# A change to a kernel

A Trainium2 kernel in raw Bass. Each change is traced through the code before it is run; then its result is given, and at the end why.

## The inputs

From the reference program:

~~~python
D_MODEL = 1024
BATCH = 1
SEQ = 256
DEPTH = 1
DEC_BATCH = 1
DEC_SEQ = 1024
PAST_LEN = 256
GRID_W = 64
EPS = 1e-6
D_HY = 512
HY_SHORT = 3
N_BANDS = 8
FILT_EMB = 1 + 2 * N_BANDS
FILT_HID = 64
DECAY_SLOW = -math.log(1e-2) / 1.5
DECAY_FAST = -math.log(1e-2) / 0.3
D_FN = 512
N_FN_GROUPS = 4
FN_GROUP = D_FN // N_FN_GROUPS
D_RG = 1024
N_RG_BLOCKS = 8
RG_BLOCK = D_RG // N_RG_BLOCKS
RG_CONV = 4
RG_C = 8.0
D_FF = -(-8 * D_MODEL // (3 * 256)) * 256
D_IN = 3 * D_HY + D_FN + 2 * D_RG + 3 * D_MODEL
SPLITS = (3 * D_HY, 3 * D_HY + D_FN, 3 * D_HY + D_FN + D_RG, 3 * D_HY + D_FN + 2 * D_RG)
kernel_name = 'hybrid_hyena_fnet_rglru_prefix_step'
_drawn_inputs = setup_inputs
def setup_inputs(seed: int = 0) -> dict:
    key = jax.random.key(seed)
    ks = iter(jax.random.split(key, 48))
    def nrm(shape, scale):
        return jax.random.normal(next(ks), shape, jnp.float32) * scale
    D = D_MODEL
    lam_u = jax.random.uniform(next(ks), (DEPTH, 2, D_RG), jnp.float32, 0.9, 0.999)
    return {
        'x_prompt': nrm((BATCH, SEQ, D), 1.0),
        'x_sample': nrm((DEC_BATCH, DEC_SEQ, D), 1.0),
        'c': nrm((DEC_BATCH, D), 1.0),
        'state_rglru': nrm((DEC_BATCH, DEPTH, 2, D_RG), 0.5),
        'c_ctx': nrm((D,), 1.0),
        'norm1_g': 1.0 + nrm((DEPTH, D), 0.02),
        'norm2_g': 1.0 + nrm((DEPTH, D), 0.02),
        'w_ada': nrm((DEPTH, D, 6 * D), 0.5 * D ** -0.5),
        'b_ada': nrm((DEPTH, 6 * D), 0.01),
        'w_in': nrm((DEPTH, D, D_IN), D ** -0.5),
        'hy_conv_w': nrm((DEPTH, HY_SHORT, 3 * D_HY), HY_SHORT ** -0.5),
        'hy_conv_b': nrm((DEPTH, 3 * D_HY), 0.01),
        'hy_f_w1': nrm((DEPTH, FILT_EMB, FILT_HID), FILT_EMB ** -0.5),
        'hy_f_b1': nrm((DEPTH, FILT_HID), 0.1),
        'hy_f_w2': nrm((DEPTH, FILT_HID, FILT_HID), FILT_HID ** -0.5),
        'hy_f_b2': nrm((DEPTH, FILT_HID), 0.1),
        'hy_f_w3': nrm((DEPTH, FILT_HID, 4 * D_HY), FILT_HID ** -0.5),
        'hy_f_freq': 1.0 + nrm((DEPTH, FILT_HID), 0.1),
        'hy_bias': nrm((DEPTH, 2, D_HY), 0.1),
        'w_a': nrm((DEPTH, D_HY, D), D_HY ** -0.5),
        'w_b': nrm((DEPTH, D_FN, D), D_FN ** -0.5),
        'rg_conv_w': nrm((DEPTH, RG_CONV, D_RG), RG_CONV ** -0.5),
        'rg_conv_b': nrm((DEPTH, D_RG), 0.01),
        'rg_wr': nrm((DEPTH, 2, N_RG_BLOCKS, RG_BLOCK, RG_BLOCK), RG_BLOCK ** -0.5),
        'rg_br': nrm((DEPTH, 2, D_RG), 0.01),
        'rg_wi': nrm((DEPTH, 2, N_RG_BLOCKS, RG_BLOCK, RG_BLOCK), RG_BLOCK ** -0.5),
        'rg_bi': nrm((DEPTH, 2, D_RG), 0.01),
        'rg_lam': jnp.log(lam_u) - jnp.log1p(-lam_u),
        'w_c': nrm((DEPTH, D_RG, D), D_RG ** -0.5),
        'w_o': nrm((DEPTH, D, D), D ** -0.5),
        'w_gu': nrm((DEPTH, D, 2 * D_FF), D ** -0.5),
        'w_down': nrm((DEPTH, D_FF, D), D_FF ** -0.5),
        'final_g': 1.0 + nrm((D,), 0.02),
    }
def setup_inputs(seed=0):
    import zlib
    import numpy as np
    out = dict(_drawn_inputs(seed))
    spreads = {}
    factors = {'state_rglru': 8.0,
     'norm1_g': 3.687,
     'norm2_g': 8.0,
     'rg_br': 29.325,
     'rg_bi': 26.166,
     'final_g': 7.554,
     'rg_conv_b': 6.258}
    for name, (base, spread) in spreads.items():
        noise = np.random.default_rng([zlib.crc32(name.encode()), seed]).standard_normal(out[name].shape)
        drawn = base * np.exp(spread * noise) if base else spread * noise
        out[name] = __import__('jax').numpy.asarray(drawn.astype(out[name].dtype))
    for name, factor in factors.items():
        out[name] = (out[name] * factor).astype(out[name].dtype)
    return out
~~~

## The kernel

This version passes the check below. Parts that the changes do not touch are left out, as marked.

~~~python
import math
from contextlib import ExitStack
import numpy as np
import concourse.bass as bass
from concourse import mybir
F32 = mybir.dt.float32
F32R = mybir.dt.float32r
ALU = mybir.AluOpType
ACT = mybir.ActivationFunctionType
AX_X = mybir.AxisListType.X
P = 128
D = 1024
KD = D // P
LAT, CTX = 1024, 256
T = LAT + CTX
NL, NC = LAT // P, CTX // P
NT = NL + NC
# ... lines 18 to 20 left out
CH = D_HY // P
# ... lines 22 to 26 left out
FILT_EMB, FILT_HID = 17, 64
FH = 9 + 3
PAD_LAT, PAD_CTX, PAD_T = 2, 2 + LAT + 2, 2 + LAT + 2 + CTX + 2
HALF_GROUPS = 24
ADA_FIRST = 8
FIRST_MIX = 3
MIX_BANKS = 5
V_N1, V_N2, V_FG, V_BADA = 0, KD, 2 * KD, 3 * KD
V_HY = V_BADA + 48
V_LAM = V_HY + 64
V_ALL = V_LAM + 2 * KD
# ... lines 38 to 142 left out
class Chain:
    def __init__(self, eng, sem):
        self.eng, self.sem, self.n = eng, sem, 0
# ... lines 146 to 155 left out
    def restart(self):
        self.settle()
        if self.n:
            self.eng.sem_clear(self.sem)
        self.n = 0
# ... lines 161 to 173 left out
class MixUnits:
    def __init__(self, base, units):
        self.base, self.units = list(base), units
    def uses(self, b):
        return len([j for j in range(self.units) if j % MIX_BANKS == b])
    def bank(self, j):
        return j % MIX_BANKS
    def nth(self, it, j):
        b = j % MIX_BANKS
        return it * self.uses(b) + (self.base[b] + j // MIX_BANKS)
    def after(self, passes):
        return [self.base[b] + passes * self.uses(b) for b in range(MIX_BANKS)]
def places(buf, width, first=0):
    def at(a, b=None, step=1):
# ... lines 188 to 193 left out
def spectrum_places(buf):
    def at(name):
# ... lines 196 to 199 left out
    return at
def inverse_places(buf):
    def at(name, a=None, b=None):
# ... lines 203 to 210 left out
    return at
# ... lines 212 to 215 left out
def build_program(nc, dr):
    ctx = ExitStack()
    with ctx:
        def sem(name):
            return ctx.enter_context(nc.semaphore(name))
        def sb(stack, name, shape, dt=F32):
            return stack.enter_context(nc.sbuf_tensor(name, shape, dt))
# ... lines 223 to 227 left out
        vec = sb(ctx, "vec", [P, V_ALL])
        mod = sb(ctx, "mod", [P, 48, 2])
# ... lines 230 to 234 left out
        sp_w = sb(ctx, "sp_w", [P, 6, 2 * KD])
        sp_pos = sb(ctx, "sp_pos", [P, 2 * KD])
        sp_neg = sb(ctx, "sp_neg", [P, 2 * KD])
        cvec = sb(ctx, "cvec", [P, KD, 2])
        csilu = sb(ctx, "csilu", [P, KD, 2])
# ... lines 240 to 248 stand in the diff
        sq0 = sb(st, "sq0", [P, T])
        y0 = sb(st, "y0", [P, T])
        rstd0 = sb(st, "rstd0", [P, T])
# ... lines 252 to 258 stand in the diff
        st.close()
        st = ExitStack()
        hin = sb(st, "hin", [P, PAD_T])
        hout = sb(st, "hout", [P, T])
        decay = sb(st, "decay", [P, NT, P])
        w3 = sb(st, "w3", [FILT_HID, 2 * P])
        taps = sb(st, "taps", [P, NT, 2, P])
        tsum = sb(st, "tsum", [P, NT, P])
        kstage = sb(st, "kstage", [P, 2 * FH, P])
        f_a = sb(st, "f_a", [P, 20, P])
        f_t = sb(st, "f_t", [P, 12, P])
# ... lines 270 to 272 left out
        fwd_l1 = fwd
        st = ExitStack()
# ... lines 275 to 283 left out
        st = ExitStack()
        fn_ch = sb(st, "fn_ch", [P, 4, P])
        fn_t = sb(st, "fn_t", [P, NT, 2, P])
        fn_u = sb(st, "fn_u", [P, NT, P])
        fn_a = sb(st, "fn_a", [P, 20, P])
        fn_tmp = sb(st, "fn_tmp", [P, 12, P])
        fn_c = sb(st, "fn_c", [P, NT, 2, P])
        fn_y = sb(st, "fn_y", [P, T])
        st.close()
        fwd_stack.close()
        st = ExitStack()
# ... lines 295 to 299 left out
        ztok = sb(st, "ztok", [P, FH, P])
        hy_a = sb(st, "hy_a", [P, 2 * FH, P])
        hy_z = sb(st, "hy_z", [P, 2 * FH, P])
# ... lines 303 to 308 left out
        st = ExitStack()
# ... lines 310 to 316 left out
        st = ExitStack()
# ... lines 318 to 321 left out
        st = ExitStack()
# ... lines 323 to 330 left out
        vec_in, consts_in, filt_in, cvec_in = sem("vec_in"), sem("consts_in"), sem("filt_in"), sem("cvec_in")
        x_loaded = [sem(f"x_loaded{k}") for k in range(KD)]
        ada_in = [sem(f"ada_in{s}") for s in range(2)]
        raw_in = [sem(f"raw_in{s}") for s in range(2)]
        hpack_in, decay_in, w3_in = sem("hpack_in"), sem("decay_in"), sem("w3_in")
# ... lines 336 to 353 left out
        ada_row_ready, mod_ready = sem("ada_row_ready"), sem("mod_ready")
# ... lines 355 to 357 left out
        taps_ready, taps_sq, ss_ready, norm_root, fa_ready, k_ready = (
            sem("taps_ready"), sem("taps_sq"), sem("ss_ready"), sem("norm_root"), sem("fa_ready"), sem("k_ready"))
# ... lines 360 to 370 left out
            sem("m_split"), sem("x1_ready"), sem("sq1_ready"))
        ms2_ready, h2_32, h2_hi, h2_ready = sem("ms2_ready"), sem("h2_32"), sem("h2_hi"), sem("h2_ready")
        f_done = [sem(f"f_done{b}") for b in range(8)]
        f_free = [sem(f"f_free{b}") for b in range(8)]
# ... lines 375 to 382 stand in the diff
        u_end = MixUnits(u_out.after(1), 3)
        def mix(b):
            return ps[FIRST_MIX + b]
        block = ctx.enter_context(nc.Block())
        stream = dr["weights"]
        @block.sync
        def _(sp):
            def load_tile(t, slot):
                sp.dma_start(w_raw[slot][:], stream[t]).then_inc(raw_in[slot], 16)
            def load_ahead(t, slot):
# ... lines 393 to 399 stand in the diff
            sp.dma_start(ident[:], dr["ident"]).then_inc(consts_in, 16)
            sp.dma_start(vec[:], dr["vec"]).then_inc(vec_in, 16)
            for g in range(2):
                sp.dma_start(ada_w[g][:], dr["w_ada"][g]).then_inc(ada_in[g], 16)
            for k in range(5):
                sp.dma_start(x_in[:, k, :], dr["x"][k]).then_inc(x_loaded[k], 16)
# ... lines 406 to 433 stand in the diff
            def l2_pass(n, slot, last):
                if not last:
                    sp.wait_ge(zc_ready, n)
                    sp.dma_start(rpack[1 - slot][:], dr["rpack"][n + 1]).then_inc(rpack_in[1 - slot], 16)
                load_ahead(L2_TILE0 + 2 * n, 0)
                load_ahead(L2_TILE0 + 1 + 2 * n, 1)
                sp.wait_ge(zc_ready, n + 1)
                sp.dma_start(dr["zc_s"][n], r_b[0][:]).then_inc(zc_stored, 16)
            with sp.Fori(0, 3) as m:
# ... lines 443 to 450 left out
            with sp.Fori(0, CH) as c:
# ... lines 452 to 457 left out
            sp.dma_start(ident3[:], dr["ident"]).then_inc(hy_const_in, 16)
            sp.dma_start(inv[:], dr["inv"]).then_inc(hy_const_in, 16)
            with sp.Fori(0, CH) as c:
# ... lines 461 to 464 left out
                for order in range(2):
# ... lines 466 to 468 left out
                    for g in range(3):
                        j = 3 * order + g
                        load_ahead(t + j, j % 2)
# ... lines 472 to 521 left out
        def _(pool):
# ... lines 523 to 526 left out
            def split(t, slot, hi, lo):
                pool.wait_ge(raw_in[slot % 2], t * 8 + (16 - 8 * (slot % 2)))
                nc.gpsimd.tensor_tensor(hi[:], w_raw[slot % 2][:], zero_col[:].to_broadcast([P, D]),
                                        ALU.add).then_inc(pool_step, 1)
                pool.wait_ge(pool_step, t + 1)
                nc.gpsimd.tensor_tensor(lo[:], w_raw[slot % 2][:], hi[:].bitcast(F32),
                                        ALU.subtract).then_inc(split_done, 1)
            with pool.Fori(0, OUT_TILE0 // 2 + 1) as m:
# ... lines 535 to 545 left out
            with pool.Fori(1, FFN_STEPS) as s:
# ... lines 547 to 552 left out
        def _(pe):
            mm = nc.tensor.matmul
            def split_product(out, w_pair, x_pair, first, last):
                mm(out, w_pair[0], x_pair[0], start=first, stop=False)
                mm(out, w_pair[0], x_pair[1], start=False, stop=False)
                return mm(out, w_pair[1], x_pair[0], start=False, stop=last)
            def projection(use, ws, xs, cols):
                for b, (a, e, _) in enumerate(PIECES):
                    pe.wait_ge(proj_free[b], use)
                    for k, (w, x) in enumerate(zip(ws, xs)):
# ... lines 563 to 566 left out
            def projection_tile(t, slot):
                pe.wait_ge(split_done, t + 1)
                projection(t + 1, [(w_hi[slot], w_lo[slot])] * KD, h_pairs,
                           [slice(k * P, k * P + P) for k in range(KD)])
            def mix_unit(units, it, j):
# ... lines 572 to 589 stand in the diff
            for j, (a, e, _) in enumerate(PIECES):
                out, done = mix_unit(u_setup, 0, j)
                mm(out[0:FILT_HID, 0:e - a], f_w1[:, :], feats[:, a:e], start=True, stop=True).then_inc(done, 1)
            for j, (a, e, _) in enumerate(PIECES):
                out, done = mix_unit(u_setup, 0, 3 + j)
                pe.wait_ge(sin_ready, j + 1)
                mm(out[0:FILT_HID, 0:e - a], f_w2[:, :], h1f[:, a:e], start=True, stop=True).then_inc(done, 1)
# ... lines 597 to 604 stand in the diff
                sq = (sq0, y0)[k % 2]
                for b, (a, e, _) in enumerate(PIECES):
                    ins = mm(ps[b][:, 0:e - a], ones[:], sq[:, a:e], start=k == 0, stop=k == KD - 1,
                             skip_group_check=True)
                    if k == KD - 1:
# ... lines 610 to 612 left out
            def fwd_unit(units, it, j, block_j, imag, a_buf, mats):
                out, done = mix_unit(units, it, j)
                for s in range(4):
                    q = 4 * block_j + s
                    o = out[:, s * P:(s + 1) * P]
                    re, im = a_buf[:, q, :], a_buf[:, IMAG_AT[q], :] if HAS_IMAG[q] else None
                    terms = [(0, re), (1, im)] if not imag else [(2, re), (0, im)]
                    terms = [x for x in terms if x[1] is not None]
                    for n, (m, part) in enumerate(terms):
                        ins = mm(o, mats[:, q, m, :], part, start=n == 0, stop=n == len(terms) - 1)
# ... lines 623 to 651 stand in the diff
                    projection_tile(2 * n + L2_TILE0, 0)
                    projection_tile(2 * n + (L2_TILE0 + 1), 1)
                    pe.wait_ge(xr_ready, n + 1)
                    pe.wait_ge(rpack_in[s], 16 * m + 16)
                    for j in range(12):
                        out, done = mix_unit(u2, n, j)
                        a, e, _ = PIECES[j % 3]
                        mm(out[:, 0:e - a], rpack[s][:, (j // 3) * P:(j // 3 + 1) * P], xr[:, a:e],
                           start=True, stop=True).then_inc(done, 1)
            pe.wait_ge(fn_const_in, 32)
            with pe.Fori(0, CH) as c:
                pe.wait_ge(fna_ready, c + 1)
                for j in range(5):
                    out, done = mix_unit(u_fn, c, j)
                    for s in range(2):
# ... lines 667 to 675 left out
                        for n, (place, m) in enumerate(terms):
                            ins = mm(o, fn_a[:, place, :], fn_ch[:, m:m + 2, :], start=n == 0,
                                     stop=n == len(terms) - 1)
                    ins.then_inc(done, 1)
                for j in range(5):
                    pe.wait_ge(mix_free[u_fn.bank(j)], u_fn.nth(c, j) + 1)
                for j in range(3):
                    out, done = mix_unit(u_fn, c, 5 + j)
                    for f in range(4 * j, min(4 * j + 4, NT)):
                        for part in range(2):
                            ins = mm(out[:, (f % 4) * P:(f % 4 + 1) * P], fn_c[:, f, part, :],
                                     fn_t[:, f, part, :], start=part == 0, stop=part == 1)
                    ins.then_inc(done, 1)
            pe.wait_ge(hy_const_in, 48)
            with pe.Fori(0, CH) as c:
                for order in range(2):
                    j0 = 14 * order
                    t = 6 * c + (L3_TILE0 + 3 * order)
                    slot = 3 * order % 2
# ... lines 695 to 698 left out
                    for j in range(3):
                        out, done = mix_unit(u3, c, j0 + j)
# ... lines 701 to 703 left out
                        ins.then_inc(done, 1)
# ... lines 705 to 710 left out
                    for j in range(5):
                        out, done = mix_unit(u3, c, j0 + 9 + j)
# ... lines 713 to 722 left out
                        ins.then_inc(done, 1)
# ... lines 724 to 767 left out
            for b in range(MIX_BANKS):
                pe.wait_ge(mix_free[b], u_out.after(1)[b])
            with pe.Fori(0, FFN_STEPS) as s:
# ... lines 771 to 784 left out
                for p, (a, e, _) in enumerate(PIECES):
# ... lines 786 to 797 left out
            for k in range(KD):
                pe.wait_ge(sq3_ready, k + 1)
                for b, (a, e, _) in enumerate(PIECES):
                    ins = mm(ps[b][:, 0:e - a], ones[:], (sq_n, y_n)[k % 2][:, a:e], start=k == 0,
# ... lines 802 to 804 left out
        def _(act):
            own = Chain(act, act_step)
            fn = nc.scalar.activation
            def take_mix(units, it, j):
                b = units.bank(j)
                act.wait_ge(mix_done[b], units.nth(it, j) + 1)
                return mix(b), mix_free[b]
            def mix_taken(units, it, j):
                act.wait_ge(mix_free[units.bank(j)], units.nth(it, j) + 1)
# ... lines 814 to 817 left out
            fn(csilu[:], cvec[:], ACT.Silu).then_inc(csilu_set, 1)
            for j in range(6):
                a, e, _ = PIECES[j % 3]
                act.wait_ge(arg_ready, j + 1)
                fn((h1f if j < 3 else h2f[:, :])[:, a:e], arg[:, a:e], ACT.Sin).then_inc(sin_ready, 1)
            act.wait_ge(sp_ready, 1)
            fn(sp_w[:, 2, :], sp_w[:, 1, :], ACT.Exp).then_inc(sp_e, 1)
            act.wait_ge(sp_ready, 2)
# ... lines 826 to 834 stand in the diff
                act.sem_inc(ada_row_ready, 1)
            for k in range(KD):
                act.wait_ge(x_loaded[k], 16)
                if k >= 2:
                    act.wait_ge(ms_ready, k - 1)
                fn((sq0, y0)[k % 2][:], x_in[:, k, :], ACT.Square).then_inc(sq_ready, 1)
            act.wait_ge(consts_set, 3)
            for b, (a, e, _) in enumerate(PIECES):
                src, free = take_proj(0, b)
                fn(rstd0[:, a:e], src[:, 0:e - a], ACT.Sqrt, bias=eps[:, 0:1], scale=1.0 / D).then_inc(free, 1)
            for k in range(KD):
                act.wait_ge(h32_ready, k + 1)
                fn(h_hi[:, k, :], x_in[:, k, :], ACT.Copy).then_inc(hi_ready, 1)
            own.restart()
            act.wait_ge(hin_zero, 1)
            def into_padded(use, dst):
                for b, (a, e, seq) in enumerate(PIECES):
# ... lines 852 to 876 stand in the diff
                    n = 2 * m + s
                    act.wait_ge(xr_ready, n)
                    into_padded(2 * n + (L2_TILE0 + 1), rin)
                    act.wait_ge(zc_ready, n)
                    for b, (a, e, _) in enumerate(PIECES):
                        src, free = take_proj(2 * n + (L2_TILE0 + 2), b)
                        fn(g_ry[:, a:e], src[:, 0:e - a], ACT.Gelu_apprx_tanh).then_inc(free, 1)
                    act.wait_ge(zc_stored, 16 * n)
                    for j in range(12):
                        d, which = j // 6, j // 3 % 2
                        a, e, _ = PIECES[j % 3]
                        src, free = take_mix(u2, n, j)
                        bias = (R_BR, R_BI)[which] + d
                        fn((r_b, i_b)[which][d][:, a:e], src[:, 0:e - a], ACT.Sigmoid,
                           bias=rpack[s][:, bias:bias + 1]).then_inc(free, 1)
                    for d in range(2):
                        for j in range(3):
                            mix_taken(u2, n, 6 * d + j)
                        own.add(fn(a_b[d][:], r_b[d][:], ACT.Exp, scale=sp_neg[:, bass.ds(2 * n + d, 1)]))
                        own.add(fn(t_b[d][:], r_b[d][:], ACT.Tanh, scale=sp_pos[:, bass.ds(2 * n + d, 1)]))
                        own.settle()
                        fn(r_b[d][:], a_b[d][:], ACT.Square).then_inc(a2_ready, 1)
                    for d in range(2):
                        act.wait_ge(m2_ready, 2 * n + (d + 1))
                        fn(r_b[d][:], r_b[d][:], ACT.Sqrt).then_inc(root_ready, 1)
                    own.restart()
            with act.Fori(0, CH) as c:
                for j in range(5):
                    src, free = take_mix(u_fn, c, j)
                    fn(fn_c[:, 2 * j:2 * j + 2, :, :].rearrange("p a b c -> p (a b c)"), src[:, 0:512],
                       ACT.Copy).then_inc(free, 1)
                act.wait_ge(zb_stored, 16 * c)
                for j in range(3):
                    src, free = take_mix(u_fn, c, 5 + j)
                    if j < 2:
                        dst = fn_y[:, 0:LAT].rearrange("p (f k) -> p k f", k=NL)[:, 4 * j:4 * j + 4, :]
                        src = src[:, 0:512].rearrange("p (k f) -> p k f", k=4)
                    else:
                        for q in range(2):
                            act.wait_ge(mix_free[u_fn.bank(5 + q)], u_fn.nth(c, 5 + q) + 1)
                        dst = fn_y[:, LAT:T].rearrange("p (f k) -> p k f", k=NC)
                        src = src[:, 0:256].rearrange("p (k f) -> p k f", k=2)
                    fn(dst, src, ACT.Copy).then_inc(free, 1)
            with act.Fori(0, CH) as c:
                for order in range(2):
                    j0 = 14 * order
                    def gate(g):
                        n = 3 * order + g
                        act.wait_ge(gate_stored, 96 * c + 16 * n)
                        for b, (a, e, _) in enumerate(PIECES):
                            src, free = take_proj(6 * c + (L3_TILE0 + 1 + n), b)
                            fn(g_st[:, a:e], src[:, 0:e - a], ACT.Sigmoid).then_inc(free, 1)
                    for j in range(3):
                        src, free = take_mix(u3, c, j0 + j)
                        w = min(4, NT - 4 * j)
                        fn(ztok[:, 4 * j:4 * j + w, :].rearrange("p a c -> p (a c)"), src[:, 0:w * P],
                           ACT.Copy).then_inc(free, 1)
                    gate(0)
                    for j in range(6):
                        src, free = take_mix(u3, c, j0 + 3 + j)
                        fn(hy_z[:, 4 * j:4 * j + 4, :].rearrange("p a c -> p (a c)"), src[:],
                           ACT.Copy).then_inc(free, 1)
                    gate(1)
                    for j in range(5):
                        src, free = take_mix(u3, c, j0 + 9 + j)
                        fn(hy_z[:, 4 * j:4 * j + 4, :].rearrange("p a c -> p (a c)"), src[:],
                           ACT.Copy).then_inc(free, 1)
                    gate(2)
            use0 = OUT_TILE0 + 1
            for n in range(16):
# ... lines 947 to 950 left out
                dst = h_hi[:, n % 12, :] if n % 12 < 8 else z2_hi[:, n - 8, :]
                fn(dst, zraw[:], ACT.Copy).then_inc(zhi_ready, 1)
            for b in range(3):
                act.wait_ge(proj_done[b], use0 + 16)
            for m in range(KD):
                act.wait_ge(side_used, KD + m + 1)
                fn(h_hi[:, 4 + m, :] if m < 4 else z2_hi[:, m - 4, :], x1[:, m, :],
                   ACT.Copy).then_inc(mhi_ready, 1)
            for k in range(KD):
# ... lines 960 to 963 left out
                fn(sq_o[:], x1[:, k, :], ACT.Square).then_inc(sq1_ready, 1)
            for b, (a, e, _) in enumerate(PIECES):
                src, free = take_mix(u_out, 0, b)
                fn(rstd[:, a:e], src[:, 0:e - a], ACT.Sqrt, bias=eps[:, 0:1], scale=1.0 / D).then_inc(free, 1)
            for k in range(KD):
                act.wait_ge(h2_32, k + 1)
                fn(h_hi[:, k, :], (y_n, sq_n)[k % 2][:], ACT.Copy).then_inc(h2_hi, 1)
            def up_bank(n):
                return (2 * n + 1) % 4, (2 * n + 1) // 4
            def ffn_step(s, first):
                for n in range(7):
                    if n < 6:
# ... lines 976 to 982 left out
                        fn(sil[n % 2][:, 0:e - a], ps[b][:, 0:e - a], ACT.Silu).then_inc(f_free[b], 1)
                    if n >= 1:
# ... lines 985 to 991 left out
                        fn(act_hi[:, q // 3, a:e], a32[q % 2][:, 0:e - a], ACT.Copy).then_inc(ahi_ready, 1)
# ... lines 993 to 995 left out
            for k in range(KD):
# ... lines 997 to 1002 left out
                fn((sq_n, y_n)[k % 2][:], x1[:, k, :], ACT.Square).then_inc(sq3_ready, 1)
# ... lines 1004 to 1007 left out
            act.sem_inc(rstd_ready, 1)
        @block.vector
        def _(dve):
            own = Chain(dve, dve_step)
            bf = Butterfly(dve, own)
            tt, ts, stt = nc.vector.tensor_tensor, nc.vector.tensor_scalar, nc.vector.scalar_tensor_tensor
            def take_mix(units, it, j):
                b = units.bank(j)
                dve.wait_ge(mix_done[b], units.nth(it, j) + 1)
                return mix(b), mix_free[b]
            def mix_taken(units, it, j):
                dve.wait_ge(mix_free[units.bank(j)], units.nth(it, j) + 1)
# ... lines 1020 to 1022 left out
            dve.wait_ge(filt_in, 64)
            for j in range(6):
                a, e, _ = PIECES[j % 3]
                src, free = take_mix(u_setup, 0, j)
# ... lines 1027 to 1030 left out
                ts(x, src[0:FILT_HID, 0:e - a], f_vec[:, layer:layer + 1], f_vec[:, 2:3], ALU.add,
                   ALU.mult).then_inc(free, 1)
                dve.wait_ge(free, u_setup.nth(0, j) + 1)
# ... lines 1034 to 1039 left out
            lam = vec[:, V_LAM:V_LAM + 16]
            w = [sp_w[:, n, :] for n in range(6)]
            own(ts(w[0], lam, -1.0, None, ALU.mult))
            own(tt(w[1], lam, w[0], ALU.min))
            own(ts(w[0], w[0], 0.0, None, ALU.max))
            dve.sem_inc(sp_ready, 1)
            dve.wait_ge(sp_e, 1)
            own(ts(w[3], w[2], 1.0, None, ALU.add))
            dve.sem_inc(sp_ready, 1)
            own(ts(w[5], w[3], 1.0, None, ALU.subtract))
            own(ts(sp_pos[:], w[5], 0.0, None, ALU.is_equal))
            own(tt(w[5], w[5], sp_pos[:], ALU.add))
            own(nc.vector.reciprocal(w[5], w[5]))
            dve.wait_ge(sp_l, 1)
            own(tt(w[4], w[4], sp_pos[:], ALU.add))
            own(tt(w[4], w[4], w[5], ALU.mult))
            own(tt(w[4], w[4], w[2], ALU.mult))
# ... lines 1057 to 1071 stand in the diff
                            vec[:, gain:gain + KD], ALU.add, ALU.mult))
            def modulated(x, root, tmp, out, shift_chunk, k, rounded, whole_ready):
                own(tt(tmp, x, root, ALU.mult))
                for a, e, s in SEQS:
                    own(ts(out[:, a:e], tmp[:, a:e], norm_a[:, k, s:s + 1],
                           mod[:, shift_chunk + k, s:s + 1], ALU.mult, ALU.add))
                dve.sem_inc(whole_ready, 1)
            def remainder(k, whole, rounded_ready, ready, count=None):
                dve.wait_ge(rounded_ready, k + 1)
                tt(h_lo[:, k, :], whole, h_hi[:, k, :].bitcast(F32), ALU.subtract).then_inc(ready, 1)
# ... lines 1082 to 1094 left out
            dve.sem_inc(hin_zero, 1)
            own.restart()
            def depthwise(out, src, taps_at, bias, count, left, last_sem):
                for a, e, seq in SEQS:
                    at = (PAD_CTX if seq else PAD_LAT) - left
                    own(ts(out[:, a:e], src[:, at:at + e - a], taps_at(0), bias, ALU.mult, ALU.add))
                for k in range(1, count):
                    for a, e, seq in SEQS:
                        at = (PAD_CTX if seq else PAD_LAT) - left + k
                        ins = stt(out[:, a:e], src[:, at:at + e - a], taps_at(k), out[:, a:e],
                                  ALU.mult, ALU.add)
                        own(ins)
                dve.sem_inc(last_sem, 1)
            def hy_conv(tile, use):
                proj_taken(use)
# ... lines 1110 to 1122 stand in the diff
                for n, (a, e, seq) in enumerate(cuts):
                    ins = tt(kstage[:, base + a:base + e, :], v[:, a:e, :],
                             rs_k[:, seq, :].unsqueeze(1).to_broadcast([P, e - a, P]), ALU.mult)
# ... lines 1126 to 1135 stand in the diff
                                 decay[:, tile, :].unsqueeze(1).to_broadcast([P, 2, P]), ALU.mult)
                        if s == 0:
# ... lines 1138 to 1174 stand in the diff
                own(nc.vector.memset(rin[:, a:e], 0.0))
            dve.sem_inc(hin_zero, 1)
            own.restart()
            with dve.Fori(0, KD // 2) as m:
                for s in range(2):
# ... lines 1180 to 1185 left out
                    for d in range(2):
                        for j in range(3):
                            mix_taken(u2, n, 6 * d + 3 + j)
                        own.add(tt(i_b[d][:], i_b[d][:], xr[:], ALU.mult))
                        dve.wait_ge(a2_ready, 2 * n + (d + 1))
                        stt(r_b[d][:], r_b[d][:], 1.0, t_b[d][:], ALU.add, ALU.mult).then_inc(m2_ready, 1)
                    for d in range(2):
# ... lines 1193 to 1195 left out
                        own(tt(i_b[d][:], r_b[d][:], i_b[d][:], ALU.mult))
# ... lines 1197 to 1202 left out
                    own.add(nc.vector.tensor_copy(fin[:, bass.ds(n, 1), 0], t_b[0][:, T - 1:T]))
                    own.add(nc.vector.tensor_copy(fin[:, bass.ds(n, 1), 1], t_b[1][:, LAT:LAT + 1]))
                    own(tt(r_b[0][:], t_b[0][:], t_b[1][:], ALU.add))
                    proj_taken(2 * n + (L2_TILE0 + 2))
                    own(tt(r_b[0][:], r_b[0][:], g_ry[:], ALU.mult))
                    dve.sem_inc(zc_ready, 1)
                    own.restart()
            with dve.Fori(0, CH) as c:
# ... lines 1211 to 1215 left out
                bf.sub(fn_a[:, 10, :], fn_u[:, NL, :], fn_u[:, NL + 1, :])
                dve.sem_inc(fna_ready, 1)
                own.restart()
            with dve.Fori(0, CH) as c:
                for order in range(2):
# ... lines 1221 to 1227 stand in the diff
                    dve.wait_ge(k_in, 32 * c + 16 * (order + 1))
                    re, im = slice(0, FH), slice(FH, 2 * FH)
                    own.add(tt(hy_a[:, re, :], hy_z[:, re, :], hy_k[:, re, :], ALU.mult))
                    own.add(tt(ztok[:, :, :], hy_z[:, im, :], hy_k[:, im, :], ALU.mult))
                    own(tt(hy_a[:, im, :], hy_z[:, re, :], hy_k[:, im, :], ALU.mult))
                    own(tt(hy_a[:, re, :], hy_a[:, re, :], ztok[:, :, :], ALU.subtract))
                    own(tt(ztok[:, :, :], hy_z[:, im, :], hy_k[:, re, :], ALU.mult))
                    own(tt(hy_a[:, im, :], hy_a[:, im, :], ztok[:, :, :], ALU.add))
                    dve.sem_inc(y_ready, 1)
                    for j in range(5):
                        mix_taken(u3, c, j0 + 9 + j)
                    b_at = inverse_places(hy_z)
                    inverse_latent(bf, b_at, places(hy_a, P), places(ztok, P))
                    inverse_context(bf, b_at, places(hy_a, P), places(ztok, P, NL))
# ... lines 1242 to 1245 left out
                    y = ztok[:, 0:NT, :].rearrange("p a c -> p (a c)")
                    own(stt(z_b[:], z_b[:], hbias[:, order:order + 1], y, ALU.mult, ALU.add))
                    own(tt(z_b[:], z_b[:], x_b[:], ALU.mult))
                    dve.sem_inc(z_ready, 1)
                own.restart()
            use0 = OUT_TILE0 + 1
            def split_z(n):
# ... lines 1253 to 1257 left out
                tt(lo, zraw[:], hi.bitcast(F32), ALU.subtract).then_inc(z_split, 1)
            def take_branch(job, m):
                dve.wait_ge(side_in[job % 2], 16 * (job // 2 + 1))
                for b, (a, e, _) in enumerate(PIECES):
                    dve.wait_ge(proj_done[b], use0 + job + 1)
                    dst = x1[:, m, a:e] if job < 8 else side[job % 2][:, a:e]
                    tt(dst, ps[b][:, 0:e - a], side[job % 2][:, a:e], ALU.mult).then_inc(proj_free[b], 1)
                if job >= 8:
                    proj_taken(use0 + job)
                    tt(x1[:, m, :], x1[:, m, :], side[job % 2][:], ALU.add).then_inc(side_used, 1)
            def split_merged(m):
# ... lines 1269 to 1271 left out
                tt(lo, x1[:, m, :], hi.bitcast(F32), ALU.subtract).then_inc(m_split, 1)
# ... lines 1273 to 1371 left out
def filter_constants():
    f32 = np.float32
    feats, windows = [], []
# ... lines 1375 to 1382 left out
    return np.concatenate(feats, axis=1).astype(f32), np.concatenate([decay, decay], axis=0)
# ... lines 1384 to 1388 left out
def kernel(x_prompt, x_sample, c, state_rglru, c_ctx, norm1_g, norm2_g, w_ada, b_ada, w_in,
# ... lines 1390 to 1395 left out
    feats, decay = filter_constants()
# ... lines 1397 to 1412 left out
    vec = np.concatenate([columns(np.asarray(norm1_g)[0]), columns(np.asarray(norm2_g)[0]),
# ... lines 1414 to 1420 left out
    w3 = np.asarray(hy_f_w3)[0].reshape(FILT_HID, 2, 2, CH, P).transpose(1, 3, 0, 2, 4).reshape(8, FILT_HID, 2 * P)
# ... lines 1422 to 1444 left out
    dr = {k: nc.dram_tensor(f"in_{k}", v.shape, F32, kind="ExternalInput").ap() for k, v in arrays.items()}
    for name, shape in (("y", (KD, P, T)), ("state_out", (P, KD, 2))):
        dr[name] = nc.dram_tensor(f"out_{name}", shape, F32, kind="ExternalOutput").ap()
    for name, shape in SCRATCH:
        dr[name] = nc.dram_tensor(f"scratch_{name}", shape, F32).ap()
# ... lines 1450 to 1454 left out
~~~

## The check

Each version is built for the chip and then run in the instruction-level simulator with its race detector on. The run must end, and the outputs must be finite and agree with the reference within bounds. A version can fail by a data race, a semaphore race, a deadlock, NaN or inf, wrong values, a read of memory that it has not written, or a refusal by the build. The simulator fills memory that was never written with NaN and refuses most reads of bytes that still belong to an earlier tile. The race detector takes semaphore waits and drains, with what follows from them, as order. Queue order serves between TensorE's matmuls and transposes, except in the row-tile case below; on another engine it does not order a compute instruction's write after an earlier compute instruction's read, whatever the distance. It also counts as data races, when nothing orders them, two engines on one PSUM bank and 32-partition quadrant, reads included; two matmuls from different row tiles of one tiling mode into one bank and quadrant; and two Pool instructions in which different Q7 cores both read or both write the same 16 partitions, the cores being counted from each operand's start partition. A wait on an engine's compute instruction covers its earlier compute instructions. Most reads of SBUF or PSUM bytes last written under another tensor's name are refused, padding included.

## Change 1, to the kernel above

~~~diff
--- before.py
+++ after.py
@@ -240,9 +240,10 @@
         ps = [ctx.enter_context(nc.psum_tensor(f"ps{b}", [P, 512], F32)) for b in range(8)]
         fwd_stack = ExitStack()
         fwd = sb(fwd_stack, "fwd", [P, FH, 3, P])
-        h2f = sb(fwd_stack, "h2f", [FILT_HID, T])
+        filt_ada = sb(fwd_stack, "filt_ada", [P, T])
+        h2f = filt_ada[0:FILT_HID, :]
+        ada_row = filt_ada[FILT_HID:FILT_HID + 2, 0:512]
         ada_w = [sb(fwd_stack, f"ada_w{s}", [P, KD * 256]) for s in range(2)]
-        ada_row = sb(fwd_stack, "ada_row", [2, 256])
         ident = sb(fwd_stack, "ident", [P, P])
         st = ExitStack()
         x_in = sb(st, "x_in", [P, KD, T])
@@ -252,7 +253,7 @@
         f_vec = sb(st, "f_vec", [FILT_HID, 3])
         f_w1 = sb(st, "f_w1", [FILT_EMB, FILT_HID])
         f_w2 = sb(st, "f_w2", [FILT_HID, FILT_HID])
-        feats = sb(st, "feats", [FILT_EMB, T])
+        feats = sq0[0:FILT_EMB, :]
         h1f = x_in[0:FILT_HID, 7, :]
         arg = x_in[0:FILT_HID, 6, :]
         turns = x_in[0:FILT_HID, 5, :]
@@ -375,8 +376,10 @@
         sil_ready, a32_ready, ahi_ready, act_ready = sem("sil_ready"), sem("a32_ready"), sem("ahi_ready"), sem("act_ready")
         sq3_ready, ms3_ready, y_out = sem("sq3_ready"), sem("ms3_ready"), sem("y_out")
         u_setup = MixUnits([0] * MIX_BANKS, 6 + 2 * ADA_FIRST)
-        u1 = MixUnits(u_setup.after(1), 5 + 1 + 3 + 4 + 3)
-        u2 = MixUnits(u1.after(8), 12)
+        u_taps = MixUnits(u_setup.after(1), 5)
+        u1 = MixUnits(u_taps.after(1), 1 + 3 + 1 + 5 + 3 + 1)
+        u1_last = MixUnits(u1.after(7), 1 + 3 + 1 + 3 + 1)
+        u2 = MixUnits(u1_last.after(1), 12)
         u_fn = MixUnits(u2.after(8), 5 + 3)
         u3 = MixUnits(u_fn.after(CH), 2 * (3 + 6 + 5))
         u_out = MixUnits(u3.after(CH), 3)
@@ -393,7 +396,7 @@
                 sp.wait_ge(split_done, t + 1)
                 load_tile(t + 2, slot)
             sp.dma_start(cvec[:], dr["cvec"]).then_inc(cvec_in, 16)
-            sp.dma_start(feats[:], dr["feats"]).then_inc(filt_in, 16)
+            sp.dma_start(feats, dr["feats"]).then_inc(filt_in, 16)
             sp.dma_start(f_w1[:], dr["f_w1"]).then_inc(filt_in, 16)
             sp.dma_start(f_w2[:], dr["f_w2"]).then_inc(filt_in, 16)
             sp.dma_start(f_vec[:], dr["f_vec"]).then_inc(filt_in, 16)
@@ -406,28 +409,36 @@
             sp.wait_ge(sin_ready, 6)
             for k in range(5, KD):
                 sp.dma_start(x_in[:, k, :], dr["x"][k]).then_inc(x_loaded[k], 16)
-            for g in range(2, ADA_FIRST):
+            for g in range(2, ADA_FIRST + 2):
                 sp.wait_ge(ada_row_ready, g - 1)
                 sp.dma_start(ada_w[g % 2][:], dr["w_ada"][g]).then_inc(ada_in[g % 2], 16)
             sp.dma_start(fwd[:], dr["fwd"]).then_inc(consts_in, 16)
             load_tile(0, 0)
             load_tile(1, 1)
             sp.wait_ge(h_ready, KD)
-            with sp.Fori(0, 8) as i:
-                sp.wait_ge(taps_ready, i)
+            def load_taps(i):
+                sp.dma_start(w3[:], dr["w3"][i]).then_inc(w3_in, 16)
                 sp.dma_start(decay[:], dr["decay"][i]).then_inc(decay_in, 16)
-                sp.dma_start(w3[:], dr["w3"][i]).then_inc(w3_in, 16)
+            def l1_pass(i, last):
                 load_ahead(2 * i, 0)
-                for g in range(2):
-                    sp.wait_ge(ada_row_ready, 2 * i + (ADA_FIRST - 1 + g))
-                    sp.dma_start(ada_w[g][:], dr["w_ada"][2 * i + (ADA_FIRST + g)]).then_inc(ada_in[g], 16)
+                if not last:
+                    sp.wait_ge(taps_ready, i + 1)
+                    load_taps(i + 1)
+                load_ahead(2 * i + 1, 1)
                 sp.wait_ge(hy_conved, 2 * i + 1)
                 sp.dma_start(dr["hy_s"][2 * i], hout[:]).then_inc(hy_stored, 16)
-                load_ahead(2 * i + 1, 1)
+                if not last:
+                    sp.wait_ge(ada_row_ready, i + (ADA_FIRST + 1))
+                    for g in range(2):
+                        sp.dma_start(ada_w[g][:], dr["w_ada"][2 * i + (ADA_FIRST + 2 + g)]).then_inc(ada_in[g], 16)
                 sp.wait_ge(k_ready, i + 1)
                 sp.dma_start(dr["k_s"][i], kstage[:]).then_inc(k_stored, 16)
                 sp.wait_ge(hy_conved, 2 * i + 2)
                 sp.dma_start(dr["hy_s"][2 * i + 1], hout[:]).then_inc(hy_stored, 16)
+            load_taps(0)
+            with sp.Fori(0, 7) as i:
+                l1_pass(i, False)
+            l1_pass(7, True)
             sp.wait_ge(hy_stored, 16 * TILES_L1)
             sp.wait_ge(k_stored, 16 * 8)
             sp.dma_start(rpack[0][:], dr["rpack"][0]).then_inc(rpack_in[0], 16)
@@ -572,18 +583,20 @@
                 b = units.bank(j)
                 pe.wait_ge(mix_free[b], units.nth(it, j))
                 return mix(b), mix_done[b]
-            def ada_row_unit(units, it, j, slot, loads):
+            def ada_row_unit(units, it, j, slots, loads):
                 out, done = mix_unit(units, it, j)
-                pe.wait_ge(ada_in[slot], loads)
-                for k in range(KD):
-                    ins = mm(out[0:2, 0:256], csilu[:, k, :], ada_w[slot][:, k * 256:(k + 1) * 256],
-                             start=k == 0, stop=k == KD - 1)
+                for n, slot in enumerate(slots):
+                    pe.wait_ge(ada_in[slot], loads)
+                    for k in range(KD):
+                        ins = mm(out[0:2, n * 256:(n + 1) * 256], csilu[:, k, :],
+                                 ada_w[slot][:, k * 256:(k + 1) * 256], start=k == 0, stop=k == KD - 1)
                 ins.then_inc(done, 1)
-            def ada_turn_unit(units, it, j, rows):
+            def ada_turn_unit(units, it, j, rows, at, width):
                 out, done = mix_unit(units, it, j)
                 pe.wait_ge(ada_row_ready, rows)
-                for q in range(2):
-                    ins = mm(out[:, 2 * q:2 * q + 2], ada_row[0:2, q * P:(q + 1) * P], ident[0:2, 0:2],
+                for q in range(width // P):
+                    ins = mm(out[:, 2 * q:2 * q + 2], ada_row[0:2, at + q * P:at + (q + 1) * P],
+                             ident[FILT_HID:FILT_HID + 2, FILT_HID:FILT_HID + 2],
                              start=True, stop=True)
                 ins.then_inc(done, 1)
             pe.wait_ge(filt_in, 64)
@@ -597,8 +610,8 @@
             pe.wait_ge(csilu_set, 1)
             pe.wait_ge(consts_in, 16)
             for g in range(ADA_FIRST):
-                ada_row_unit(u_setup, 0, 6 + 2 * g, g % 2, 16 * (g // 2 + 1))
-                ada_turn_unit(u_setup, 0, 7 + 2 * g, g + 1)
+                ada_row_unit(u_setup, 0, 6 + 2 * g, [g % 2], 16 * (g // 2 + 1))
+                ada_turn_unit(u_setup, 0, 7 + 2 * g, g + 1, g % 2 * 256, 256)
             pe.wait_ge(consts_set, 3)
             for k in range(KD):
                 pe.wait_ge(sq_ready, k + 1)
@@ -623,29 +636,36 @@
                 ins.then_inc(done, 1)
             pe.wait_ge(h_ready, KD)
             pe.wait_ge(consts_in, 32)
-            with pe.Fori(0, 8) as i:
-                pe.wait_ge(w3_in, 16 * i + 16)
+            def taps_units(units, it, j0, loads):
+                pe.wait_ge(w3_in, loads)
                 for j in range(5):
-                    out, done = mix_unit(u1, i, j)
+                    out, done = mix_unit(units, it, j0 + j)
                     for s in range(2):
                         tile = 2 * j + s
                         ins = mm(out[:, s * 256:(s + 1) * 256], h2f[:, tile * P:(tile + 1) * P], w3[:, :],
                                  start=True, stop=True)
                     ins.then_inc(done, 1)
+            def l1_pass(i, units, it, last):
                 projection_tile(2 * i, 0)
-                out, done = mix_unit(u1, i, 5)
+                out, done = mix_unit(units, it, 0)
                 pe.wait_ge(ss_ready, i + 1)
                 mm(out[:, 0:2 * P], ones[:], ss_k[:, :, :], start=True, stop=True).then_inc(done, 1)
                 pe.wait_ge(fa_ready, 2 * i + 1)
                 for j in range(3):
-                    fwd_unit(u1, i, 6 + j, j, False, f_a, fwd_l1)
-                for g in range(2):
-                    ada_row_unit(u1, i, 9 + 2 * g, g, 16 * i + 16 * (ADA_FIRST // 2 + 1))
-                    ada_turn_unit(u1, i, 10 + 2 * g, 2 * i + (ADA_FIRST + g + 1))
+                    fwd_unit(units, it, 1 + j, j, False, f_a, fwd_l1)
+                ada_row_unit(units, it, 4, range(2), 16 * i + 16 * (ADA_FIRST // 2 + 1))
+                if not last:
+                    taps_units(units, it, 5, 16 * i + 32)
                 projection_tile(2 * i + 1, 1)
                 pe.wait_ge(fa_ready, 2 * i + 2)
+                j0 = 5 if last else 10
                 for j in range(3):
-                    fwd_unit(u1, i, 13 + j, j, True, f_a, fwd_l1)
+                    fwd_unit(units, it, j0 + j, j, True, f_a, fwd_l1)
+                ada_turn_unit(units, it, j0 + 3, i + (ADA_FIRST + 1), 0, 512)
+            taps_units(u_taps, 0, 0, 16)
+            with pe.Fori(0, 7) as i:
+                l1_pass(i, u1, i, False)
+            l1_pass(7, u1_last, 0, True)
             with pe.Fori(0, KD // 2) as m:
                 for s in range(2):
                     n = 2 * m + s
@@ -826,9 +846,9 @@
             fn(sp_w[:, 4, :], sp_w[:, 3, :], ACT.Ln).then_inc(sp_l, 1)
             for g in range(ADA_FIRST):
                 src, free = take_mix(u_setup, 0, 6 + 2 * g)
-                if g:
-                    act.wait_ge(mod_ready, g)
-                fn(ada_row[0:2, :], src[0:2, 0:256], ACT.Copy).then_inc(own.sem, 1)
+                if g > 1:
+                    act.wait_ge(mod_ready, g - 1)
+                fn(ada_row[0:2, g % 2 * 256:g % 2 * 256 + 256], src[0:2, 0:256], ACT.Copy).then_inc(own.sem, 1)
                 own.n += 1
                 own.settle()
                 act.sem_inc(free, 1)
@@ -852,25 +872,33 @@
                     src, free = take_proj(use, b)
                     at = PAD_CTX if seq else PAD_LAT + a
                     fn(dst[:, at:at + e - a], src[:, 0:e - a], ACT.Copy).then_inc(free, 1)
-            with act.Fori(0, 8) as i:
+            def taps_squares(i):
                 act.wait_ge(taps_ready, i + 1)
                 act.wait_ge(k_stored, 16 * i)
                 fn(kstage[:, 0:2 * NT, :], taps[:, :, :, :].rearrange("p n d c -> p (n d) c"),
                    ACT.Square).then_inc(taps_sq, 1)
+            def l1_pass(i, units, it, last):
                 act.wait_ge(hy_conved, 2 * i)
                 into_padded(2 * i + 1, hin)
-                src, free = take_mix(u1, i, 5)
+                src, free = take_mix(units, it, 0)
                 fn(rs_k[:, :, :], src[:, 0:2 * P].rearrange("p (s c) -> p s c", s=2), ACT.Sqrt,
                    bias=eps[:, 0:1]).then_inc(free, 1)
-                for g in range(2):
-                    src, free = take_mix(u1, i, 9 + 2 * g)
-                    act.wait_ge(mod_ready, 2 * i + (ADA_FIRST + g))
-                    own(fn(ada_row[0:2, :], src[0:2, 0:256], ACT.Copy))
-                    act.sem_inc(free, 1)
-                    act.sem_inc(ada_row_ready, 1)
+                src, free = take_mix(units, it, 4)
+                act.wait_ge(mod_ready, i + ADA_FIRST)
+                own(fn(ada_row[0:2, :], src[0:2, :], ACT.Copy))
+                act.sem_inc(free, 1)
+                act.sem_inc(ada_row_ready, 1)
                 act.wait_ge(hy_conved, 2 * i + 1)
                 into_padded(2 * i + 2, hin)
+                if not last:
+                    taps_squares(i + 1)
                 own.restart()
+            act.wait_ge(taps_ready, 1)
+            fn(kstage[:, 0:2 * NT, :], taps[:, :, :, :].rearrange("p n d c -> p (n d) c"),
+               ACT.Square).then_inc(taps_sq, 1)
+            with act.Fori(0, 7) as i:
+                l1_pass(i, u1, i, False)
+            l1_pass(7, u1_last, 0, True)
             act.wait_ge(hin_zero, 2)
             with act.Fori(0, KD // 2) as m:
                 for s in range(2):
@@ -1057,15 +1085,15 @@
             own(tt(w[4], w[4], w[0], ALU.add))
             own(ts(sp_pos[:], w[4], RG_C, None, ALU.mult))
             own(ts(sp_neg[:], w[4], -RG_C, None, ALU.mult))
-            def ada_add(units, it, j, group):
+            def ada_add(units, it, j, group, n):
                 src, free = take_mix(units, it, j)
-                tt(mod[:, bass.ds(2 * group, 2), :], src[:, 0:4].rearrange("p (a b) -> p a b", a=2),
-                   vec[:, bass.ds(2 * group + V_BADA, 2)].unsqueeze(2).to_broadcast([P, 2, 2]),
+                tt(mod[:, bass.ds(2 * group, n), :], src[:, 0:2 * n].rearrange("p (a b) -> p a b", a=n),
+                   vec[:, bass.ds(2 * group + V_BADA, n)].unsqueeze(2).to_broadcast([P, n, 2]),
                    ALU.add).then_inc(free, 1)
                 dve.wait_ge(free, units.nth(it, j) + 1)
                 dve.sem_inc(mod_ready, 1)
             for g in range(ADA_FIRST):
-                ada_add(u_setup, 0, 7 + 2 * g, g)
+                ada_add(u_setup, 0, 7 + 2 * g, g, 2)
             def norm_scale(gain, scale_chunk):
                 for s in range(2):
                     own(stt(norm_a[:, :, s], mod[:, scale_chunk:scale_chunk + KD, s], 1.0,
@@ -1110,13 +1138,13 @@
                 dve.wait_ge(hy_stored, 16 * tile)
                 depthwise(hout, hin, lambda k: vec[:, bass.ds(4 * tile + (V_HY + k), 1)],
                           vec[:, bass.ds(4 * tile + (V_HY + 3), 1)], 3, 1, hy_conved)
-            def first_stage(src, dst, tmp, context_at):
+            def first_stage(src, dst, tmp):
                 out = spectrum_places(dst)
                 real_dft_even(bf, places(src, P), places(tmp, P), out)
                 real_dft_odd(bf, places(src, P), places(tmp, P), out)
                 real_dft_context(bf, places(src, P, NL), out)
-            def take_k(i, j, imag):
-                src, free = take_mix(u1, i, (13 if imag else 6) + j)
+            def take_k(units, it, unit, j, imag):
+                src, free = take_mix(units, it, unit)
                 base = FH * imag + 4 * j
                 v = src[:, :].rearrange("p (a c) -> p a c", a=4)
                 cuts = [(0, 4, 0)] if j < 2 else [(0, 1, 0), (1, 4, 1)]
@@ -1126,10 +1154,10 @@
                     if n < len(cuts) - 1:
                         own(ins)
                 ins.then_inc(free, 1)
-            with dve.Fori(0, 8) as i:
-                dve.wait_ge(decay_in, 16 * i + 16)
+            def make_taps(units, it, j0, loads):
+                dve.wait_ge(decay_in, loads)
                 for j in range(5):
-                    src, free = take_mix(u1, i, j)
+                    src, free = take_mix(units, it, j0 + j)
                     for s in range(2):
                         tile = 2 * j + s
                         ins = tt(taps[:, tile, :, :], src[:, 256 * s:256 * s + 256].rearrange("p (d c) -> p d c", d=2),
@@ -1138,37 +1166,45 @@
                             own(ins)
                     ins.then_inc(free, 1)
                 for j in range(5):
-                    mix_taken(u1, i, j)
+                    mix_taken(units, it, j0 + j)
                 own(nc.vector.memset(taps[0:1, 0, 1, :], 0.0))
                 own(nc.vector.memset(taps[0:1, NL, 1, :], 0.0))
                 dve.sem_inc(taps_ready, 1)
+            def l1_pass(i, units, it, last):
                 own(tt(tsum[:, :, :], taps[:, :, 0, :], taps[:, :, 1, :], ALU.add))
                 dve.wait_ge(taps_sq, i + 1)
                 for seq, (a, e) in enumerate(((0, 2 * NL), (2 * NL, 2 * NT))):
                     own(nc.vector.tensor_reduce(ss_k[:, seq, :], kstage[:, a:e, :].rearrange("p n c -> p c n"),
                                                 AX_X, ALU.add))
                 dve.sem_inc(ss_ready, 1)
-                first_stage(tsum, f_a, f_t, None)
+                first_stage(tsum, f_a, f_t)
                 dve.sem_inc(fa_ready, 1)
                 own(tt(tsum[:, :, :], taps[:, :, 0, :], taps[:, :, 1, :], ALU.subtract))
-                mix_taken(u1, i, 5)
+                hy_conv(2 * i, 2 * i + 1)
+                mix_taken(units, it, 0)
                 own(nc.vector.reciprocal(rs_k[:, :, :], rs_k[:, :, :]))
-                hy_conv(2 * i, 2 * i + 1)
                 for j in range(3):
-                    take_k(i, j, 0)
+                    take_k(units, it, 1 + j, j, 0)
                 for j in range(3):
-                    mix_taken(u1, i, 6 + j)
-                first_stage(tsum, f_a, f_t, None)
+                    mix_taken(units, it, 1 + j)
+                first_stage(tsum, f_a, f_t)
                 dve.sem_inc(fa_ready, 1)
-                for g in range(2):
-                    ada_add(u1, i, 10 + 2 * g, 2 * i + (ADA_FIRST + g))
+                j0 = 5 if last else 10
+                if not last:
+                    make_taps(units, it, 5, 16 * i + 32)
                 for j in range(3):
-                    take_k(i, j, 1)
+                    take_k(units, it, j0 + j, j, 1)
+                ada_add(units, it, j0 + 3, 2 * i + ADA_FIRST, 4)
                 for j in range(3):
-                    mix_taken(u1, i, 13 + j)
+                    mix_taken(units, it, j0 + j)
                 dve.sem_inc(k_ready, 1)
                 hy_conv(2 * i + 1, 2 * i + 2)
                 own.restart()
+            make_taps(u_taps, 0, 0, 16)
+            own.restart()
+            with dve.Fori(0, 7) as i:
+                l1_pass(i, u1, i, False)
+            l1_pass(7, u1_last, 0, True)
             dve.wait_ge(hy_stored, 16 * TILES_L1)
             dve.wait_ge(k_stored, 16 * 8)
             for a, e in ((0, PAD_LAT), (PAD_LAT + LAT, PAD_CTX), (PAD_CTX + CTX, PAD_T)):
@@ -1221,7 +1257,7 @@
                     j0 = 14 * order
                     for j in range(3):
                         mix_taken(u3, c, j0 + j)
-                    first_stage(ztok, hy_a, hy_z, None)
+                    first_stage(ztok, hy_a, hy_z)
                     dve.sem_inc(hya_ready, 1)
                     for j in range(6):
                         mix_taken(u3, c, j0 + 3 + j)
~~~

### Trace

1. The hunks in order.
 - `filt_ada` [128, T] replaces `h2f` and `ada_row`, as partitions 0:64 and 64:66; `ada_row` is now 512 wide.
 - `feats` becomes `sq0[0:17, :]`.
 - Mix counts: `u_taps` (5), `u1` (14, 7 passes), `u1_last` (9).
 - SP: the setup ada loads run to g=9; `load_taps` runs one pass ahead; `l1_pass` is reordered and its last pass peeled.
 - PE: `ada_row_unit` takes a slot list, `ada_turn_unit` takes an offset and width and uses `ident[64:66, 64:66]`; `taps_units` moves mid-pass.
 - ACT: ada copies by halves in setup, one 512 copy per pass; `taps_squares(i + 1)` at the pass end.
 - DVE: `ada_add` takes n chunks; `make_taps` sits between the second `first_stage` and the imaginary `take_k`; `hy_conv(2 * i)` is earlier; `first_stage` loses an unused argument.

2. `feats` inside `sq0`: can ACT's first Square overwrite it early? ACT reaches that Square after `wait_ge(arg_ready, j + 1)` up to 6. DVE reaches those arguments through `take_mix(u_setup, 0, j)`, which waits for `mix_done` of the `f_w1` matmuls. All `feats` reads are finished by then. `sq0` is allocated before the alias, and the Square rewrites every partition before the `ones` matmul reads them. Closed.

3. Is the partition-64 operand legal? The turn has `lhsT` at 64:66, `rhs` `ident[64:66, 64:66]` at 64, and output from PSUM partition 0. The Trainium skill (TensorE page) takes the row tile from the operands' start at 0/32/64/96, so both sides agree on row 64. That block of the identity is a 2x2 identity. ACT writes from PSUM partitions 0:2 to SBUF start 64, a quadrant start. `h2f` is disjoint by partition.

4. Row tiles: does the row-64 matmul meet another row tile in one bank? Each unit first waits `mix_free[b]` for its bank, so the bank's former matmuls have completed and been evacuated. The two or four matmuls inside a turn all use row tile 64. No unordered pair appears.

5. Double row unit: n=0 runs k=0..7 over columns 0:256, then n=1 starts over 256:512 of the same bank. By the skill's PSUM page, the second start clears bits and leaves data. The first group has finished and receives no further matmul, so its values stand.

6. Setup halves: g=2 writes half 0 after `mod_ready` 1, and group 0's turn is then complete. g=7 waits 6, so group 5 is complete. Pass 0 writes both halves after `mod_ready` 8. Pass i waits i+8, and the previous `ada_add` gave exactly that. The turn waits `ada_row_ready` i+9: 9 at i=0, 16 at i=7, matching 8 setup increments plus one per pass.

7. Ada weights: g=8 is loaded after `ada_row_ready` 7, when row unit 6 has read slot 0; g=9 after 8, when unit 7 has read slot 1. Each slot then has 5 loads, 80. Pass i waits 80+16i: 80, 128 at i=3, 192 at i=7. The loads inside passes 0..6 fetch groups 10..23, so each slot ends at 12 loads, 192. They wait `ada_row_ready` i+9, so unit 4's reads are complete.

8. Chunks: `group` = 2i+8, so `mod` 16+4i..19+4i; i=3 gives 28..31 and i=7 gives 44..47. Source columns 0:8 are written by q=0..3. Slot 0 holds the even group and feeds the first 256 columns. The widths agree.

9. Mix counts: setup leaves banks at 5,5,4,4,4 and `u_taps` makes 6,6,5,5,5. `u1` uses are 3,3,3,3,2, so seven passes give 27,27,26,26,19. `u1_last` adds 2,2,2,2,1, giving 29,29,28,28,20, which is the base of `u2`. PE, ACT and DVE all use unit 0, 1..3, 4, then 5..9, 10..12, 13; in the last pass 5..7 and 8. These agree.

10. Taps prefetch: does `load_taps(i + 1)` overwrite `w3` or `decay` in use? It waits `taps_ready` i+1, raised after DVE took all five units and passed `mix_taken`. PE then has no `w3` read pending. Each semaphore has one DMA in flight. PE and DVE wait 16i+32: 32 at i=0, 128 at i=6, which are 2 and 8 loads.

11. Taps overwrite: `make_taps` for pass i+1 writes `taps` while pass i is open. Pass i's readers are the two `tsum` operations, settled through `own`, and ACT's Square, covered by `dve.wait_ge(taps_sq, i + 1)`. The imaginary `first_stage` reads only `tsum`. Nothing remains on the old bytes.

12. `kstage`: Square for i+1 waits `k_stored` 16(i+1). That store follows `k_ready` i+1, raised after the imaginary units are taken. DVE next writes `kstage` after `taps_sq` i+2. `rs_k` is rewritten by ACT only after `hy_conved` 2i+2, beyond all of pass i's `take_k` reads. `f_a` is rewritten only after `mix_taken` on 1..3 and on the imaginary units. Ordered.

13. Is there a wait cycle? In pass i PE needs units 0 and 4 taken by ACT before banks 0 and 4 serve 5 and 9. ACT needs `hy_conved` 2i, the projection and `mod_ready` i+8, all earlier. DVE has `fa_ready` 2i+2 raised before it waits on taps, so PE's imaginary units do not block. ACT's final wait on `k_stored` needs DVE, PE and SP. SP first needs `split_done`, `hy_conved` 2i+1 and `ada_row_ready` i+9, and ACT has already raised the last. DVE's second convolution needs `proj_taken(2 * i + 2)`, which ACT performs before `taps_squares`. It also needs `hy_stored` 16(2i+1), stored earlier in SP's order. The next pass's `taps_sq` i+2 follows. Pass 7 omits both halves of the taps handoff everywhere, so its counts end at 8.

14. Chains: DVE restarts after the preliminary `make_taps`, so the loop body begins at `own.n` 0; each pass restarts, the peeled one included. ACT's preliminary Square does not use its chain. Bounds: `w3`/`decay` index at most 7, `w_ada` at most 23. The SBUF change removes `feats` and `ada_row`, while `filt_ada` costs the same per partition as `h2f`.

15. Whether an omitted line waits on the old final 24 of `mod_ready` or `ada_row_ready` cannot be seen; no printed line does. The riskiest new access is the mid-pass overwrite of `taps`, closed by `dve.wait_ge(taps_sq, i + 1)` and the settled `tsum` subtract. No fault was found, so the forecast is a pass.

Verdict before the run: it passes the check (chance of passing: 86 in 100).

### Result

The version passed the check.

## Why change 1 passed

A near version deadlocked:

~~~text
DeadlockException: Deadlock detected!
simulate(): machine quiescent with 10 timeline(s) still parked — deadlock:
  Core 0: DVE waits for an instruction of its own.
  The program has branches, so an instruction said to be still to come may never run.
  Core 0: DVE is stuck at I-5715 (RegisterAlu, just before kernel.py:1177): dve_step (Sem157) is 1 and must be >= 8. DVE I-5712 (TensorTensor, kernel.py:1174) adds 1 on each pass of its loop, and DVE is stuck in that loop at I-5715; 470 more instructions would add to it.
[cut]
~~~

From that version to this one:

~~~diff
--- before.py
+++ after.py
@@ -1202,4 +1202,5 @@
                 own.restart()
             make_taps(u_taps, 0, 0, 16)
+            own.restart()
             with dve.Fori(0, 7) as i:
                 l1_pass(i, u1, i, False)
~~~

The place most easily broken is the DVE's own step count at the loop entry. Hoisting the first `make_taps(u_taps, 0, 0, 16)` out of the `Fori` puts seven counted instructions before it: five `own(ins)` for `s == 0` and two memsets. Chain waits carry numbers fixed when the body is traced, while `own.restart()` at the end of `l1_pass` clears the semaphore on every trip. The body is therefore right only if it is traced from `own.n` 0, which the new `own.restart()` after the preliminary taps ensures.

The near version lacks that line. Its first instruction in the loop, the `tsum` add, becomes the eighth, so its wait is traced as 8. The first trip meets it with 7 + 1. The restart then clears the count; on the second trip the add gives 1, likely the state in the message: `dve_step` "is 1 and must be >= 8", with a TensorTensor in the loop adding 1 on each pass.

The rule comes from the code: a chain must stand at zero where a loop that restarts it begins. The peeled `l1_pass(7, u1_last, 0, True)` follows a restarted body, so it also starts at zero. The taps overwrite is separately ordered by `dve.wait_ge(taps_sq, i + 1)` and the settled subtract into `tsum`.

On a chip. No chip run of this version is shown, and a pass in the simulator leaves that open.

The trace in hindsight. Step 14 decided it: "DVE restarts after the preliminary `make_taps`, so the loop body begins at `own.n` 0". It did not count the seven instructions that make the line necessary, and step 15 named the `taps` overwrite as the riskiest access instead. Recounted, the mix counts, the ada loads up to 192 and `ada_row_ready` up to 16 all hold. Step 15 rested on left-out lines, namely whether something still awaits the old final 24 of `mod_ready` or `ada_row_ready`; the clean run settles that doubt for the simulator. The chain's waiting code is also left out, but the message confirms its count.

To carry over. When counted instructions are hoisted in front of a loop whose body ends by clearing its step semaphore, check that the trace-time count is back at zero on entry and compare the body's first wait with what its second trip can reach.
